# A change to a kernel

A Trainium2 kernel in Tile for eight cores. Each change is traced through the code before it is run; then its result is given, and at the end why.

## The inputs

From the reference program:

~~~python
D_MODEL = 1024
BATCH = 1
SEQ = 256
DEPTH = 1
DEC_BATCH = 1
DEC_SEQ = 512
PAST_LEN = 128
D_REC = 512
N_REC_HEADS = 8
REC_HEAD = D_REC // N_REC_HEADS
CONV_W = 4
CONV_LEFT = 2
LRU_C = 8.0
D_SGU = 512
N_SGU_HEADS = 8
SGU_HEAD = D_SGU // N_SGU_HEADS
CHUNK = 128
D_MIX = D_REC + D_SGU
D_IN = 2 * D_REC + 2 * D_SGU
N_GROUPS = 4
N_EXP_PER_GROUP = 4
N_EXPERTS = N_GROUPS * N_EXP_PER_GROUP
TOP_K = 2
D_EXPERT = 512
D_PLE = 256
EPS = 1e-6
kernel_name = "hymba_style_rglru_sgu_hiermoe_encoder"
~~~

The reference program's inputs, by name, type and shape, before any split over the cores:

~~~text
x_prompt: bfloat16 [1, 256, 1024]
x_sample: bfloat16 [1, 512, 1024]
p_prompt: bfloat16 [1, 1, 256, 256]
p_sample: bfloat16 [1, 1, 512, 256]
g_mix: bfloat16 [1, 1024]
w_in: bfloat16 [1, 1024, 2048]
conv_w: bfloat16 [1, 4, 512]
conv_b: bfloat16 [1, 512]
lru_w_a: bfloat16 [1, 2, 8, 64, 64]
lru_b_a: bfloat16 [1, 2, 512]
lru_w_x: bfloat16 [1, 2, 8, 64, 64]
lru_b_x: bfloat16 [1, 2, 512]
lru_lambda: bfloat16 [1, 2, 512]
sgu_ln_g: bfloat16 [1, 512]
sgu_ln_b: bfloat16 [1, 512]
sgu_w_s: bfloat16 [1, 8, 128, 128]
sgu_b_s: bfloat16 [1, 8, 128]
g_rec_out: bfloat16 [1, 512]
g_sgu_out: bfloat16 [1, 512]
w_out: bfloat16 [1, 1024, 1024]
g_ffn: bfloat16 [1, 1024]
w_router_group: bfloat16 [1, 1024, 4]
b_router_group: bfloat16 [1, 4]
w_router_expert: bfloat16 [1, 1024, 16]
b_router_expert: bfloat16 [1, 16]
w_exp_gate: bfloat16 [1, 16, 1024, 512]
w_exp_up: bfloat16 [1, 16, 1024, 512]
w_exp_down: bfloat16 [1, 16, 512, 1024]
g_ple: bfloat16 [1, 1024]
w_ple_gate: bfloat16 [1, 1024, 1024]
w_ple_proj: bfloat16 [1, 256, 1024]
g_final: bfloat16 [1024]
~~~

## The kernel

This version passes the check below.

~~~python
import concourse.bass as bass
import concourse.tile as tile
from concourse import mybir
from concourse.masks import make_identity
F32 = mybir.dt.float32
BF = mybir.dt.bfloat16
ALU = mybir.AluOpType
AF = mybir.ActivationFunctionType
AX = mybir.AxisListType
GROUPS = [list(range(8))]
EPS = 1e-6
W = 26
HW = W // 2
NS = 8 * W
def input_shard_spec():
    c8 = ("core_a", "core_b", "hbm")
    return {
        "p_prompt": (None, None, c8, None),
        "p_sample": (None, None, c8, None),
        "conv_w": (None, None, c8),
        "conv_b": (None, c8),
        "lru_w_a": (None, None, c8, None, None),
        "lru_b_a": (None, None, c8),
        "lru_w_x": (None, None, c8, None, None),
        "lru_b_x": (None, None, c8),
        "lru_lambda": (None, None, c8),
        "sgu_ln_g": (None, c8),
        "sgu_ln_b": (None, c8),
        "sgu_w_s": (None, c8, None, None),
        "sgu_b_s": (None, c8, None),
    }
def kernel(tc, ins, outs):
    nc = tc.nc
    from contextlib import ExitStack
    with ExitStack() as st:
        body(nc, tc, ins, outs, st)
def body(nc, tc, ins, outs, st):
    sb = st.enter_context(tc.sbuf_pool(name="sb", bufs=1))
    pp = st.enter_context(tc.psum_pool(name="ps", bufs=8))
    sgs = st.enter_context(tc.sbuf_pool(name="sgs", bufs=3))
    def ps(shape, dt=F32):
        return pp.tile(shape, dt, name="bank")
    shared = {"x_sb": "A", "fin_all": "A", "xT": "B", "z0": "B", "z1": "c1b", "zz1": "c1b", "zz2": "c2", "h": "c2",
              "tr": "c3", "hT": "c3", "ti": "c4", "y0": "c4", "av": "c5", "h2": "c5", "bv": "c6", "th": "c6",
              "dg": "c7", "vh": "c4b", "y1": "c7", "xs0": "c8", "xs1": "c6", "hg": "c9", "xr1": "c4b", "win": "c8", "junkV": "c9", "a2": "c10", "t": "c10"}
    def T(name, shape, dt=F32):
        return sb.tile(shape, dt, name=name, tag=shared.get(name, name))
    def dep(later, earlier):
        tc.add_manual_dep(later.ins, earlier.ins.name,
                          mybir.DependencyInfo(mybir.DependencyClass.Sync, mybir.DependencyReason.DATA))
    man = tc.manual_schedule()
    man.__enter__()
    x_sb = T("x_sb", [128, 6, 1024], BF)
    xs_v = ins["x_sample"][0].rearrange("(i p) d -> p i d", p=128)
    nc.sync.dma_start(x_sb[:, 0:2, :], ins["x_prompt"][0].rearrange("(i p) d -> p i d", p=128))
    nc.sync.dma_start(x_sb[:, 2:4, :], xs_v[:, 0:2, :])
    gmix = T("gmix", [128, 8], BF)
    nc.sync.dma_start(gmix[:], ins["g_mix"][0].rearrange("(k p) -> p k", p=128), allow_slow_non_contiguous=True)
    pid = nc.partition_id()
    win = T("win", [128, 8, 4, 64], BF)
    win_v = ins["w_in"][0].rearrange("(k p) n -> p k n", p=128)
    for slot, q in enumerate((0, 2, 1, 3)):
        nc.scalar.dma_start(win[:, :, slot], win_v[:, :, bass.ds(pid * 64 + q * 512, 64)])
    small = T("small", [128, 3], BF)
    ident = T("ident", [128, 128], BF)
    make_identity(nc, ident[:])
    cw = T("cw", [64, 4], BF)
    cb = T("cb", [128, 2], BF)
    cbv = ins["conv_b"][0].rearrange("(c o) -> c o", o=1)
    wa = T("wa", [128, 64], BF)
    wx = T("wx", [128, 64], BF)
    ws = T("ws", [128, 128], BF)
    lnb = T("lnb", [128, 64], BF)
    bs = T("bs", [1, 128], BF)
    nc.gpsimd.dma_start(small[:, 2:3], ins["lru_lambda"][0].rearrange("d (c o) -> (d c) o", o=1))
    nc.gpsimd.dma_start(ws[:], ins["sgu_w_s"][0, 0])
    nc.gpsimd.dma_start(lnb[:], ins["sgu_ln_b"][0:1, :].to_broadcast([128, 64]))
    nc.gpsimd.dma_start(bs[:], ins["sgu_b_s"][0])
    nc.gpsimd.dma_start(wa[:], ins["lru_w_a"][0, :, 0].rearrange("d i j -> (d i) j"))
    nc.gpsimd.dma_start(wx[:], ins["lru_w_x"][0, :, 0].rearrange("d i j -> (d i) j"))
    nc.gpsimd.dma_start(x_sb[:, 4:6, :], xs_v[:, 2:4, :])
    ones = T("ones", [128, 512], BF)
    nc.vector.memset(ones[:], 1.0)
    onesf = T("onesf", [128, 128])
    nc.vector.memset(onesf[:], 1.0)
    mhalf = T("mhalf", [128, 8])
    nc.vector.memset(mhalf[:], -0.5)
    zz1 = T("zz1", [128, 776], BF)
    nc.vector.memset(zz1[:, 0:2], 0.0)
    nc.vector.memset(zz1[:, 258:260], 0.0)
    nc.vector.memset(zz1[:, 772:773], 0.0)
    bind = T("bind", [128, 2], BF)
    nc.vector.memset(bind[:], 0.0)
    nc.vector.memset(bind[0:64, 0:1], 1.0)
    nc.vector.memset(bind[64:128, 1:2], 1.0)
    spe = T("spe", [128, 4])
    nc.scalar.activation(spe[:, 3:4], mhalf[:, 0:1], AF.Ln, scale=-2.0)
    def warm(n, rhs):
        pw = ps([128, rhs.shape[-1]])
        for i in range(n):
            nc.tensor.matmul(pw[:], ones[0:rhs.shape[0], 0:128], rhs, start=True, stop=True)
    warm(9, ones[:])
    epst = T("epst", [128, 1])
    nc.vector.memset(epst[:], EPS)
    euler = T("euler", [128, 1])
    nc.vector.memset(euler[:], 2.718281828459045)
    wout = T("wout", [128, 8, 1024], BF)
    wo_v = ins["w_out"][0].rearrange("(s r c) n -> s c r n", s=2, c=64)
    gcat = T("gcat", [128, 8], BF)
    xown = T("xown", [96, 1024], BF)
    p_sb = T("p_sb", [96, 256], BF)
    gffn = T("gffn", [96, 1024], BF)
    gplec = T("gplec", [128, 8], BF)
    gplef = T("gplef", [128, 8])
    gfin = T("gfin", [96, 1024], BF)
    wr = T("wr", [128, 8, 20], BF)
    br = T("br", [96, 20], BF)
    w1 = T("w1", [128, 2, 8, 512], BF)
    w3 = T("w3", [128, 2, 8, 512], BF)
    w2 = T("w2", [128, 2, 4, 1024], BF)
    wproj = T("wproj", [128, 2, 1024], BF)
    wple = T("wple", [128, 8, 1024], BF)
    def load_expert(dst, src, e, parts=2, after=None):
        v = ins[src][0, bass.ds(pid * 2 + e, 1)].rearrange("o (k p) n -> p (o k) n", p=128)
        n = v.shape[1] // parts
        for i in range(parts):
            d = nc.sync.dma_start(dst[:, e, i * n:i * n + n], v[:, i * n:i * n + n])
            if after is not None:
                dep(d, after)
    xT = T("xT", [128, 8, 768], BF)
    ssq = T("ssq", [128, 6])
    rs = T("rs", [128, 6])
    junkA = T("junkA", [128, 1024], BF)
    junkV = T("junkV", [128, 1024], BF)
    dg = T("dg", [128, 6, 128])
    zz2 = T("zz2", [128, 768])
    g2 = T("g2", [128, 768], BF)
    gsq = T("gsq", [128, 768], BF)
    u = T("u", [128, 768], BF)
    vt = T("vt", [128, 6, 64], BF)
    stt = T("stt", [128, 12])
    spm = T("spm", [128, 1])
    cwf = T("cwf", [64, 4])
    cbf = T("cbf", [128, 2])
    dcw = T("dcw", [64, 4, 2, 64], BF)
    halfi = T("halfi", [128, 2, 64], BF)
    hb = T("hb", [128, 2])
    spr = T("spr", [128, 1])
    wsT = T("wsT", [128, 128], BF)
    B2 = T("B2", [128, 128])
    off = (2, 260, 516)
    seqs = ((0, 256, 2), (256, 512, 260))
    xc = T("xc", [128, 768], BF)
    tr = T("tr", [128, 768])
    ti = T("ti", [128, 768])
    av = T("av", [128, 768])
    a2 = T("a2", [128, 768])
    bv = T("bv", [128, 768])
    hh_ = T("hh_", [128, 768], BF)
    yT = T("yT", [128, 8, 96], BF)
    ysl = (yT[:, :, 0:32], yT[:, :, 32:96])
    p1, p2, pS = {}, {}, {}
    def rev(t0, n):
        return slice(t0 + n - 1, t0 - 1 if t0 else None, -1)
    def own(ap, n):
        return ap.rearrange("c (s f) -> c s f", s=8)
    def transpose_x(j):
        for i in (2 * j, 2 * j + 1):
            pt = ps([128, 8, 128], BF)
            for k in range(8):
                nc.tensor.transpose(pt[:, k, :], x_sb[:, i, k * 128:(k + 1) * 128], ident[:])
            ev = nc.vector.tensor_copy(xT[:, :, i * 128:(i + 1) * 128], pt[:])
        return ev
    def sumsq(i, dve=False):
        if dve:
            nc.vector.tensor_tensor_reduce(junkV[:], x_sb[:, i, :], x_sb[:, i, :], 1.0, 0.0, ALU.mult, ALU.add, ssq[:, i:i + 1])
        else:
            nc.scalar.activation(junkA[:], x_sb[:, i, :], AF.Square, accum_out=ssq[:, i:i + 1])
    def scale_rows(j):
        js = slice(2 * j, 2 * j + 2)
        nc.vector.tensor_scalar(ssq[:, js], ssq[:, js], 1.0 / 1024, EPS, ALU.mult, ALU.add)
        nc.gpsimd.tensor_tensor(rs[:, js], ssq[:, js], mhalf[:, 0:2], ALU.pow)
    def scale_mm(j):
        S = ps([128, 256])
        for ii in range(2):
            i = 2 * j + ii
            nc.vector.tensor_scalar(dg[:, i, :], ident[:], rs[:, i:i + 1], None, ALU.mult)
            nc.tensor.matmul(S[:, ii * 128:(ii + 1) * 128], onesf[:], dg[:, i, :], start=True, stop=True)
        Ss = T("Ss%d" % (j % 2), [128, 256])
        nc.scalar.copy(Ss[:], S[:])
        pS[j] = Ss
    def z_mm(j, m):
        p = ps([128, 256])
        for k in range(8):
            nc.tensor.matmul(p[:], win[:, k, 2 * m:2 * m + 2, :].rearrange("p q c -> p (q c)"),
                             xT[:, k, j * 256:(j + 1) * 256], start=k == 0, stop=k == 7)
        (p1, p2)[m][j] = p
    def z_out(j, m):
        if m:
            cs = slice(j * 256, (j + 1) * 256)
            nc.vector.tensor_tensor(zz2[:, cs], p2[j][:], pS[j][:], ALU.mult)
            nc.scalar.activation(g2[:, cs], zz2[:, cs], AF.Gelu_apprx_tanh)
            nc.gpsimd.tensor_tensor(gsq[64:128, cs], g2[64:128, cs], g2[64:128, cs], ALU.mult)
        else:
            nc.vector.tensor_tensor(zz1[:, off[j]:off[j] + 256], p1[j][:], pS[j][:], ALU.mult)
    def gelu_u(j):
        nc.scalar.activation(u[64:128, j * 256:(j + 1) * 256], zz1[64:128, off[j]:off[j] + 256], AF.Gelu_apprx_tanh)
    def stats_mm(j):
        pst = pstat[0]
        js = slice(2 * j, 2 * j + 2)
        pv = ps([128, 2, 64], BF)
        for ii in range(2):
            ts = slice((2 * j + ii) * 128, (2 * j + ii + 1) * 128)
            nc.tensor.transpose(pv[:, ii, :], g2[64:128, ts], ident[64:128, 64:128])
            nc.tensor.matmul(pst[:, 2 * j + ii:2 * j + ii + 1], g2[64:128, ts], ones[64:128, 0:1], start=True, stop=True)
        for ii in range(2):
            i = 2 * j + ii
            nc.tensor.matmul(pst[:, 6 + i:7 + i], gsq[64:128, i * 128:(i + 1) * 128], ones[64:128, 0:1], start=True, stop=True)
        return pv
    def conv(q, c0, c1):
        t0, n, o = seqs[q]
        m = c1 - c0
        pc = ps([128, m])
        for k in range(4):
            nc.tensor.matmul(pc[:], dcw[:, k].rearrange("p a c -> p (a c)"), zz1[0:64, o - 2 + c0 + k:o - 2 + c0 + k + m],
                             start=k == 0, stop=k == 3)
        nc.scalar.activation(xc[0:64, t0 + c0:t0 + c1], pc[0:64, :], AF.Identity, bias=cbf[0:64, 0:1])
        last = t0 + n - 1 - c1
        nc.vector.tensor_scalar(xc[64:128, t0 + n - 1 - c0:last if last >= 0 else None:-1], pc[64:128, :], cbf[64:128, 0:1], None, ALU.add)
    def gates(q):
        t0, n, o = seqs[q]
        s = slice(t0, t0 + n)
        for (dst, w, b) in ((tr, wa, 0), (ti, wx, 1)):
            pr = ps([128, n])
            nc.tensor.matmul(pr[0:64, :], w[0:64, :], xc[0:64, s], start=True, stop=True)
            nc.tensor.matmul(pr[64:128, :], w[64:128, :], xc[64:128, s], start=True, stop=True)
            nc.scalar.activation(dst[:, s], pr[:], AF.Tanh, bias=hb[:, b:b + 1], scale=0.5)
        nc.vector.scalar_tensor_tensor(bv[:, s], ti[:, s], 1.0, xc[:, s], ALU.add, ALU.mult)
    def decay(q):
        t0, n, o = seqs[q]
        s = slice(t0, t0 + n)
        nc.scalar.activation(av[:, s], tr[:, s], AF.Exp, bias=spm[:], scale=spm[:])
        nc.vector.scalar_tensor_tensor(a2[:, s], av[:, s], 1.0, av[:, s], ALU.min, ALU.mult)
        nc.vector.tensor_scalar(a2[:, s], a2[:, s], 1.0, None, ALU.min)
    def root(q):
        t0, n, o = seqs[q]
        s = slice(t0, t0 + n)
        nc.scalar.activation(a2[:, s], a2[:, s], AF.Sqrt, bias=1.0, scale=-1.0)
    def scan(q):
        t0, n, o = seqs[q]
        s = slice(t0, t0 + n)
        nc.vector.tensor_tensor(bv[:, s], bv[:, s], a2[:, s], ALU.mult)
        nc.vector.tensor_tensor_scan(hh_[:, s], av[:, s], bv[:, s], 0.0, ALU.mult, ALU.add)
        ph = ps([64, n])
        nc.tensor.matmul(ph[:], halfi[:, 0, :], hh_[:, s], start=True, stop=False)
        nc.tensor.matmul(ph[:], halfi[:, 1, :], hh_[:, rev(t0, n)], start=False, stop=True)
        return ph
    def rec_out(q, ph):
        t0, n, o = seqs[q]
        nc.vector.tensor_tensor(ysl[q][0:64], own(ph[:], n), own(g2[0:64, t0:t0 + n], n), ALU.mult)
    def win_scale(slot, eng):
        eng.tensor_tensor(win[:, :, slot], win[:, :, slot], gmix[:].unsqueeze(2).to_broadcast([128, 8, 64]), ALU.mult)
    def sgu_mm(q):
        t0, n, o = seqs[q]
        pm = ps([128, n])
        for i in range(n // 128):
            nc.tensor.matmul(pm[64:128, i * 128:(i + 1) * 128], vh[:, t0 // 128 + i, :], wsT[:], start=True, stop=True)
        return pm
    def sgu_out(q, pm):
        t0, n, o = seqs[q]
        s = slice(t0, t0 + n)
        nc.vector.scalar_tensor_tensor(sgt[64:128, s].rearrange("c (i t) -> c i t", t=128),
                                       pm[64:128, :].rearrange("c (i t) -> c i t", t=128), cbf[64:128, 1:2],
                                       B2[64:128, :].unsqueeze(1).to_broadcast([64, n // 128, 128]), ALU.mult, ALU.add)
        nc.gpsimd.tensor_tensor(ysl[q][64:128], own(sgt[64:128, s], n), own(u[64:128, s], n), ALU.mult)
    sgt = T("sgt", [128, 768], BF)
    vh = T("vh", [128, 6, 64], BF)
    def recurrence_constants():
        nc.vector.tensor_copy(cwf[:], cw[:])
        nc.vector.tensor_copy(cbf[:, 0:1], cb[:, 0:1])
        nc.vector.tensor_copy(cbf[64:128, 1:2], cb[64:128, 1:2])
        for k in range(4):
            nc.vector.tensor_scalar(dcw[:, k], ident[0:64, 0:64].unsqueeze(1).to_broadcast([64, 2, 64]), cwf[:, k:k + 1], None, ALU.mult)
    def recurrence_constants2():
        nc.vector.tensor_scalar(halfi[:].rearrange("p a c -> p (a c)"), ident[:], 0.5, None, ALU.mult)
        nc.vector.tensor_scalar(hb[:], small[:, 0:2], 0.5, None, ALU.mult)
        nc.vector.tensor_scalar(spr[:], small[:, 2:3], -1.0, 0.0, ALU.mult, ALU.max)
        nc.vector.tensor_tensor(spr[:], spr[:], spe[:, 2:3], ALU.add)
        nc.vector.tensor_scalar(spm[:], spr[:], -4.0, None, ALU.mult)
    ev = transpose_x(0)
    sumsq(0)
    sumsq(1)
    for j, k in ((0, "lru_b_a"), (1, "lru_b_x")):
        dep(nc.sync.dma_start(small[:, j:j + 1], ins[k][0].rearrange("d (c o) -> (d c) o", o=1)), ev)
    nc.sync.dma_start(cw[:], ins["conv_w"][0].rearrange("k c -> c k"), allow_slow_non_contiguous=True)
    nc.sync.dma_start(cb[0:64, 0:1], cbv)
    nc.sync.dma_start(cb[64:128, 0:1], cbv)
    nc.sync.dma_start(cb[64:128, 1:2], ins["sgu_ln_g"][0].rearrange("(c o) -> c o", o=1))
    for s_ in range(2):
        for hf in range(2):
            nc.sync.dma_start(wout[s_ * 64:s_ * 64 + 64, hf * 4:hf * 4 + 4], wo_v[s_][:, hf * 4:hf * 4 + 4])
    nc.sync.dma_start(gcat[0:64, :], ins["g_rec_out"][0].rearrange("(r c) -> c r", c=64), allow_slow_non_contiguous=True)
    nc.sync.dma_start(gcat[64:128, :], ins["g_sgu_out"][0].rearrange("(r c) -> c r", c=64), allow_slow_non_contiguous=True)
    load_expert(w1, "w_exp_gate", 0)
    scale_rows(0)
    transpose_x(1)
    warm(9, ones[:])
    win_scale(0, nc.vector)
    win_scale(1, nc.vector)
    sumsq(2)
    sumsq(3)
    z_mm(0, 0)
    scale_rows(1)
    nc.vector.scalar_tensor_tensor(spe[:, 0:1], small[:, 2:3], -1.0, small[:, 2:3], ALU.mult, ALU.min)
    nc.gpsimd.tensor_tensor(spe[:, 1:2], euler[:], spe[:, 0:1], ALU.pow)
    win_scale(2, nc.vector)
    win_scale(3, nc.vector)
    z_mm(1, 0)
    nc.scalar.activation(spe[:, 2:3], spe[:, 1:2], AF.Ln, bias=1.0)
    scale_mm(0)
    z_mm(0, 1)
    recurrence_constants()
    scale_mm(1)
    z_out(0, 0)
    sumsq(4)
    sumsq(5)
    transpose_x(2)
    z_out(1, 0)
    scale_rows(2)
    z_out(0, 1)
    z_mm(1, 1)
    z_mm(2, 1)
    z_out(1, 1)
    scale_mm(2)
    conv(0, 0, 256)
    z_mm(2, 0)
    recurrence_constants2()
    gelu_u(0)
    z_out(2, 1)
    conv(1, 0, 255)
    pstat = [ps([128, 12])]
    pv0 = stats_mm(0)
    pv1 = stats_mm(1)
    z_out(2, 0)
    gates(0)
    pv2 = stats_mm(2)
    nc.vector.tensor_copy(stt[:], pstat[0][:])
    st_all = T("st_all", [128, 8, 12])
    with tc.collective(replica_groups=GROUPS, shared_outs=[st_all[:]], sems=1) as cc:
        cc.remote_dma_broadcast_einops(st_all[:], stt[:], remote_sem=cc.sems[0], repeat="R p f -> S p R f")
        cc.wait_inc(cc.sems[0], 16, acquire=[st_all[:]])
    conv(1, 255, 512)
    gelu_u(1)
    gelu_u(2)
    gcf = T("gcf", [128, 8])
    nc.vector.tensor_copy(gcf[:], gcat[:])
    pws = ps([128, 128], BF)
    nc.tensor.transpose(pws[:], ws[:], ident[:])
    for j, pv in enumerate((pv0, pv1, pv2)):
        nc.vector.tensor_copy(vt[:, 2 * j:2 * j + 2, :], pv[:])
    nc.vector.tensor_copy(wsT[:], pws[:])
    warm(2, ones[:])
    sts = T("sts", [128, 12])
    got_stats = nc.vector.tensor_reduce(sts[:], st_all[:].rearrange("p r s -> p s r"), AX.X, ALU.add)
    nc.vector.tensor_scalar(sts[:], sts[:], 1.0 / 512, None, ALU.mult)
    var = T("var", [128, 6])
    nc.vector.tensor_tensor(var[:], sts[:, 0:6], sts[:, 0:6], ALU.mult)
    nc.vector.tensor_tensor(var[:], sts[:, 6:12], var[:], ALU.subtract)
    nc.vector.tensor_scalar(var[:], var[:], 0.0, EPS, ALU.max, ALU.add)
    rstd = T("rstd", [128, 6])
    nc.gpsimd.tensor_tensor(rstd[:], var[:], mhalf[:, 0:6], ALU.pow)
    gates(1)
    pB = ps([128, 128])
    nc.tensor.matmul(pB[64:128, :], lnb[:], wsT[:], start=True, stop=False)
    nc.tensor.matmul(pB[64:128, :], ones[0:1, 0:64], bs[:], start=False, stop=True)
    nc.vector.tensor_copy(B2[64:128, :], pB[64:128, :])
    for i in range(6):
        nc.vector.tensor_scalar(vh[:, i, :], vt[:, i, :], sts[:, i:i + 1], rstd[:, i:i + 1], ALU.subtract, ALU.mult)
    decay(1)
    decay(0)
    root(1)
    root(0)
    for r in range(5):
        nc.scalar.mul(wout[:, r], wout[:, r], gcf[:, r:r + 1])
    pm0 = sgu_mm(0)
    pm1 = sgu_mm(1)
    ph1 = scan(1)
    sgu_out(0, pm0)
    sgu_out(1, pm1)
    warm(4, ones[:])
    ph0 = scan(0)
    rec_out(1, ph1)
    rec_out(0, ph0)
    utri = T("utri", [96, 96], BF)
    nc.gpsimd.memset(utri[:], 0.0)
    nc.gpsimd.affine_select(out=utri[:], in_=utri[:], compare_op=ALU.is_ge, fill=1.0, base=0,
                            pattern=[[-1, 96]], channel_multiplier=1)
    iota1 = T("iota1", [96, W], BF)
    nc.gpsimd.iota(iota1[:], [[1, W]], base=1, channel_multiplier=0, allow_small_or_imprecise_dtypes=True)
    late = [(xown[0:32, :], ins["x_prompt"][0, bass.ds(pid * 32, 32), :]),
            (xown[32:96, :], ins["x_sample"][0, bass.ds(pid * 64, 64), :]),
            (gffn[:], ins["g_ffn"][0:1, :].to_broadcast([96, 1024])),
            (wr[:, :, 0:4], ins["w_router_group"][0].rearrange("(k p) e -> p k e", p=128)),
            (wr[:, :, 4:20], ins["w_router_expert"][0].rearrange("(k p) e -> p k e", p=128)),
            (br[:, 0:4], ins["b_router_group"][0:1, :].to_broadcast([96, 4])),
            (br[:, 4:20], ins["b_router_expert"][0:1, :].to_broadcast([96, 16])),
            (p_sb[0:32, :], ins["p_prompt"][0, 0]), (p_sb[32:96, :], ins["p_sample"][0, 0])]
    for (d_, s_) in late:
        dep(nc.sync.dma_start(d_, s_, allow_slow_non_contiguous=True), got_stats)
    dep(nc.sync.dma_start(wproj[:], ins["w_ple_proj"][0].rearrange("(k p) n -> p k n", p=128)), got_stats)
    load_expert(w3, "w_exp_up", 0, after=got_stats)
    mg = T("mg", [128, 8, 96], BF)
    with tc.collective(replica_groups=GROUPS, shared_outs=[mg[:]], sems=1) as cc:
        cc.remote_dma_broadcast_einops(mg[:], yT[:], remote_sem=cc.sems[0], rearrange="R P S F -> S P R F")
        cc.wait_inc(cc.sems[0], 16, acquire=[mg[:]])
    warm(7, yT[:].rearrange("p s f -> p (s f)")[:, 0:512])
    for r in range(5, 8):
        nc.vector.tensor_scalar(wout[:, r], wout[:, r], gcf[:, r:r + 1], None, ALU.mult)
    msq = T("msq", [128, 8, 96], BF)
    got_mg = nc.vector.tensor_tensor(msq[:], mg[:], mg[:], ALU.mult)
    load_expert(w2, "w_exp_down", 0, after=got_mg)
    load_expert(w1, "w_exp_gate", 1, after=got_mg)
    h = T("h", [96, 1024])
    hg = T("hg", [96, 1024], BF)
    hgT = T("hgT", [128, 8, 96], BF)
    sq1 = T("sq1", [96, 4])
    s2 = T("s2", [96, 2])
    pab = {}
    def wout_mm(n, lo, hi):
        ns = slice(n * 256, (n + 1) * 256)
        if lo == 0:
            pab[n] = (ps([96, 256]), ps([96, 256]))
        pa, pb = pab[n]
        for r in range(lo, hi):
            nc.tensor.matmul(pa[:], mg[0:64, r, :], wout[0:64, r, ns], start=r == 0, stop=r == 7)
            nc.tensor.matmul(pb[:], mg[64:128, r, :], wout[64:128, r, ns], start=r == 0, stop=r == 7)
    def h_out(n):
        ns = slice(n * 256, (n + 1) * 256)
        pa, pb = pab[n]
        nc.vector.scalar_tensor_tensor(h[:, ns], pa[:], s2[:, 0:1], xown[:, ns], ALU.mult, ALU.add)
        nc.vector.scalar_tensor_tensor(h[:, ns], pb[:], s2[:, 1:2], h[:, ns], ALU.mult, ALU.add)
        if n == 3:
            nc.vector.tensor_tensor(hg[:, 768:896], h[:, 768:896], gffn[:, 768:896], ALU.mult)
            nc.gpsimd.tensor_tensor(hg[:, 896:1024], h[:, 896:1024], gffn[:, 896:1024], ALU.mult)
        else:
            nc.gpsimd.tensor_tensor(hg[:, ns], h[:, ns], gffn[:, ns], ALU.mult)
        nc.scalar.activation(junkA[0:96, ns], h[:, ns], AF.Square, accum_out=sq1[:, n:n + 1])
    def hg_tr(n):
        pt = ps([128, 2, 96], BF)
        for k in range(2):
            nc.tensor.transpose(pt[:, k, :], hg[:, n * 256 + k * 128:n * 256 + (k + 1) * 128], ident[0:96, 0:96])
        nc.scalar.copy(hgT[:, 2 * n:2 * n + 2, :], pt[:])
    wout_mm(0, 0, 5)
    pss = ps([96, 2])
    for r in range(8):
        nc.tensor.matmul(pss[:], msq[:, r, :], bind[:], start=r == 0, stop=r == 7)
    sm = T("sm", [96, 2])
    nc.scalar.activation(sm[:], pss[:], AF.Sqrt, bias=epst[0:96, :], scale=1.0 / 512)
    nc.vector.reciprocal(s2[:], sm[:])
    wout_mm(0, 5, 8)
    h_out(0)
    wout_mm(1, 0, 8)
    h_out(1)
    wout_mm(2, 0, 8)
    hg_tr(0)
    h_out(2)
    wout_mm(3, 0, 8)
    hg_tr(1)
    h_out(3)
    pT = T("pT", [128, 2, 96], BF)
    ppt = ps([128, 2, 96], BF)
    for k in range(2):
        nc.tensor.transpose(ppt[:, k, :], p_sb[:, k * 128:(k + 1) * 128], ident[0:96, 0:96])
    warm(1, ones[:])
    hg_tr(2)
    nc.scalar.copy(pT[:], ppt[:])
    warm(2, ones[:])
    hg_tr(3)
    def rms(sq, nm):
        m = T("m" + nm, [96, 1])
        nc.vector.tensor_reduce(m[:], sq[:], AX.X, ALU.add)
        nc.vector.tensor_scalar(m[:], m[:], 1.0 / 1024, EPS, ALU.mult, ALU.add)
        r = T("r" + nm, [96, 1])
        nc.gpsimd.tensor_tensor(r[:], m[:], mhalf[0:96, 0:1], ALU.pow)
        return r
    r1 = rms(sq1, "f")
    pl = ps([96, 20])
    for k in range(8):
        nc.tensor.matmul(pl[:], hgT[:, k, :], wr[:, k, :], start=k == 0, stop=k == 7)
    lg = T("lg", [96, 20])
    nc.vector.scalar_tensor_tensor(lg[:], pl[:], r1[:], br[:], ALU.mult, ALU.add)
    t = T("t", [96, 1024], BF)
    nc.scalar.mul(t[:], hg[:], r1[:])
    gm = T("gm", [96, 2])
    nc.vector.tensor_reduce(gm[:, 0:1], lg[:, 0:4], AX.X, ALU.max)
    pen = T("pen", [96, 4])
    nc.vector.tensor_scalar(pen[:], lg[:, 0:4], gm[:, 0:1], -1e30, ALU.is_lt, ALU.mult)
    le = T("le", [96, 16])
    nc.vector.tensor_tensor(le[:].rearrange("p (g e) -> p g e", g=4), lg[:, 4:20].rearrange("p (g e) -> p g e", g=4),
                            pen[:].unsqueeze(2).to_broadcast([96, 4, 4]), ALU.add)
    m8 = T("m8", [96, 8])
    nc.vector.max(m8[:], le[:])
    mask = T("mask", [96, 16], BF)
    nc.vector.tensor_scalar(mask[:], le[:], m8[:, 1:2], None, ALU.is_ge)
    proj = T("proj", [96, 1024])
    pj = [ps([96, 512]) for n in range(2)]
    for n in range(2):
        for k in range(2):
            nc.tensor.matmul(pj[n][:], pT[:, k, :], wproj[:, k, n * 512:(n + 1) * 512], start=k == 0, stop=k == 1)
    ppos = ps([96, 16])
    nc.tensor.matmul(ppos[:], utri[:], mask[:], start=True, stop=True)
    posm = T("posm", [96, 8, 2], BF)
    nc.vector.scalar_tensor_tensor(posm[:].rearrange("p d e -> p (d e)"), ppos[:], 1.0, mask[:], ALU.add, ALU.mult)
    pcnt = ps([1, 16])
    nc.tensor.matmul(pcnt[:], ones[0:96, 0:1], mask[:], start=True, stop=True)
    warm(2, ones[:])
    P = T("P", [96, 2, 8, W], BF)
    for e in range(2):
        nc.vector.tensor_tensor(P[:, e], iota1[:].unsqueeze(1).to_broadcast([96, 8, W]),
                                posm[:, :, e:e + 1].to_broadcast([96, 8, W]), ALU.is_equal)
    cntf = T("cntf", [1, 1])
    nc.vector.tensor_reduce(cntf[:], pcnt[:], AX.X, ALU.max)
    cnti = T("cnti", [1, 1], mybir.dt.int32)
    nc.vector.tensor_copy(cnti[:], cntf[:])
    for n in range(2):
        nc.scalar.mul(proj[:, n * 512:(n + 1) * 512], pj[n][:], 0.5)
    xr = [T("xr%d" % e, [128, 2, 8, 4, W], BF) for e in range(2)]
    with tc.collective(replica_groups=GROUPS, shared_outs=[xr[0][:], xr[1][:]], sems=3) as cc:
        for e in range(2):
            xs = T("xs%d" % e, [128, 2, 8, 4, W], BF)
            for kk in range(4):
                pg = ps([128, 2, 8, W])
                for k in range(2):
                    nc.tensor.matmul(pg[:, k].rearrange("p d w -> p (d w)"), t[:, (2 * kk + k) * 128:(2 * kk + k + 1) * 128],
                                     P[:, e].rearrange("p d w -> p (d w)"), start=True, stop=True)
                ev = nc.vector.tensor_copy if kk % 2 else nc.scalar.copy
                k2 = 2 * (kk % 2)
                ev(xs[:, kk // 2, :, k2:k2 + 2, :].rearrange("p d k w -> p k d w"), pg[:])
                if kk % 2:
                    cc.remote_dma_broadcast_einops(xr[e][:, kk // 2].rearrange("p r k w -> p r (k w)"),
                                                   xs[:, kk // 2].rearrange("p r k w -> p r (k w)"),
                                                   remote_sem=cc.sems[kk // 2 if e == 0 else 2], rearrange="R P S F -> S P R F")
        cc.wait_inc(cc.sems[0], 16, acquire=[xr[0][:, 0]])
        cc.wait_inc(cc.sems[1], 16, acquire=[xr[0][:, 1]])
        cc.wait_inc(cc.sems[2], 32, acquire=[xr[1][:]])
    warm(5, t[:, 0:512])
    count = nc.values_load(cnti[0:1, 0:1], min_val=0, max_val=96)
    gs = T("gs", [96, 1])
    es = T("es", [96, 1])
    den = T("den", [96, 1])
    nm1 = T("nm1", [96, 1])
    ge = T("ge", [96, 4])
    ex = T("ex", [96, 16])
    sx = T("sx", [96, 16])
    def gates_moe(out):
        nc.vector.tensor_scalar(gm[:, 1:2], gm[:, 0:1], -1.0, None, ALU.mult)
        nc.vector.tensor_scalar(nm1[:], m8[:, 0:1], -1.0, None, ALU.mult)
        nc.scalar.activation(ge[:], lg[:, 0:4], AF.Exp, bias=gm[:, 1:2], accum_out=gs[:])
        nc.scalar.activation(ex[:], le[:], AF.Exp, bias=nm1[:])
        nc.vector.scalar_tensor_tensor(sx[:], le[:], m8[:, 1:2], ex[:], ALU.is_ge, ALU.mult, accum_out=es[:])
        nc.vector.tensor_tensor(den[:], es[:], gs[:], ALU.mult)
        nc.vector.reciprocal(den[:], den[:])
        nc.vector.tensor_scalar(out, sx[:], den[:], None, ALU.mult)
    with tc.If(count > W):
        ovg = T("ovg", [96, 16])
        ovt = T("ovt", [96, 16])
        gates_moe(ovt[:])
        nc.vector.scalar_tensor_tensor(ovg[:], posm[:].rearrange("p d e -> p (d e)"), float(W), ovt[:], ALU.is_gt, ALU.mult)
        tT = T("tT", [128, 8, 96], BF)
        ptt = ps([128, 8, 96], BF)
        for k in range(8):
            nc.tensor.transpose(ptt[:, k, :], t[:, k * 128:(k + 1) * 128], ident[0:96, 0:96])
        nc.vector.tensor_copy(tT[:], ptt[:])
        hTf = T("hTf", [128, 4, 96], BF)
        sgf = T("sgf", [128, 96], BF)
        pf = [ps([128, 96]) for j in range(2)]
        pd = ps([96, 512])
        w13 = wple[:].rearrange("p (j k) n -> p j (k n)", j=2)
        pce = ps([1, 16])
        nc.tensor.matmul(pce[:], ones[0:96, 0:1], mask[:], start=True, stop=True)
        cnte = T("cnte", [1, 16], mybir.dt.int32)
        cntt = T("cntt", [1, 16], mybir.dt.int32)
        nc.vector.tensor_copy(cnte[:], pce[:])
        with tc.For_i(0, 16, 1) as ex_:
            here = nc.values_load(cnte[0:1, 0:1], min_val=0, max_val=96)
            with tc.If(here > W):
                for (dst, src) in ((w13[:, 0], "w_exp_gate"), (w13[:, 1], "w_exp_up"), (w2[:, 1].rearrange("p k n -> p (k n)"), "w_exp_down")):
                    v = ins[src][0, bass.ds(ex_, 1)].rearrange("o (k p) n -> p (o k) n", p=128)
                    nc.sync.dma_start(dst.rearrange("p (k n) -> p k n", k=v.shape[1]), v)
                for m in range(4):
                    for j in range(2):
                        for k in range(8):
                            nc.tensor.matmul(pf[j][:], w13[:, j, k * 512 + m * 128:k * 512 + (m + 1) * 128], tT[:, k, :], start=k == 0, stop=k == 7)
                    nc.scalar.activation(sgf[:], pf[0][:], AF.Silu)
                    nc.vector.tensor_tensor(hTf[:, m, :], sgf[:], pf[1][:], ALU.mult)
                for n in range(2):
                    for m in range(4):
                        nc.tensor.matmul(pd[:], hTf[:, m, :], w2[:, 1, m, n * 512:(n + 1) * 512], start=m == 0, stop=m == 3)
                    nc.vector.scalar_tensor_tensor(h[:, n * 512:(n + 1) * 512], pd[:], ovg[:, 0:1], h[:, n * 512:(n + 1) * 512], ALU.mult, ALU.add)
            nc.vector.tensor_copy(ovt[:], ovg[:])
            nc.vector.tensor_copy(ovg[:, 0:15], ovt[:, 1:16])
            nc.vector.tensor_copy(cntt[:], cnte[:])
            nc.vector.tensor_copy(cnte[:, 0:15], cntt[:, 1:16])
    gate = T("gate", [96, 8, 2], BF)
    gates_moe(gate[:].rearrange("p r e -> p (r e)"))
    Pg = T("Pg", [96, 2, 2, 8, HW], BF)
    PTg = T("PTg", [8 * HW, 4, 96], BF)
    for e in range(2):
        for a in range(2):
            nc.vector.tensor_tensor(Pg[:, e, a], P[:, e, :, a * HW:(a + 1) * HW], gate[:, :, e:e + 1].to_broadcast([96, 8, HW]), ALU.mult)
    hT = T("hT", [128, 2, 4, NS], BF)
    z = [T("z%d" % e, [8 * HW, 2, 2, 512], BF) for e in range(2)]
    y = [T("y%d" % e, [8 * HW, 2, 2, 512], BF) for e in range(2)]
    first = [None]
    def gate_up(e):
        xv = [xr[e][:, k // 4, :, k % 4].rearrange("p r (a b) -> p a r b", a=2) for k in range(8)]
        for m in range(4):
            pgu = ps([128, 2, NS])
            ms_ = slice(m * 128, (m + 1) * 128)
            for j, w in enumerate((w1, w3)):
                for k in range(8):
                    mm = nc.tensor.matmul(pgu[:, j, :].rearrange("p (a r b) -> p a r b", a=2, r=8), w[:, e, k, ms_], xv[k],
                                          start=k == 0, stop=k == 7)
                    first[0] = first[0] or mm
            sg = sgs.tile([128, NS], BF, name="sg")
            nc.scalar.activation(sg[:], pgu[:, 0, :], AF.Silu)
            nc.vector.tensor_tensor(hT[:, e, m, :], sg[:], pgu[:, 1, :], ALU.mult)
            if e:
                if m == 0:
                    nc.vector.tensor_copy(gplef[:], gplec[:])
                for k in (2 * m, 2 * m + 1):
                    nc.vector.tensor_scalar(wple[:, k], wple[:, k], gplef[:, k:k + 1], None, ALU.mult)
    def down(e, n):
        for a in range(2):
            py = ps([8 * HW, 512])
            for m in range(4):
                nc.tensor.matmul(py[:], hT[:, e, m, a * 8 * HW:(a + 1) * 8 * HW], w2[:, e, m, n * 512:(n + 1) * 512],
                                 start=m == 0, stop=m == 3)
            if e and n and a:
                nc.scalar.copy(y[e][:, n, a, 0:256], py[:, 0:256])
                nc.vector.tensor_copy(y[e][:, n, a, 256:512], py[:, 256:512])
            else:
                ev = nc.vector.tensor_copy if a else nc.scalar.copy
                ev(y[e][:, n, a], py[:])
    def send(cc, e, n, sem):
        cc.remote_dma_broadcast_einops(z[e][:, n].rearrange("p a f -> p (a f)"), y[e][:, n].rearrange("p a f -> p (a f)"),
                                       remote_sem=sem, rearrange="R (S w) f -> S (R w) f")
    gate_up(0)
    load_expert(w3, "w_exp_up", 1, after=first[0])
    load_expert(w2, "w_exp_down", 1, after=first[0])
    for hf in range(4):
        nc.sync.dma_start(wple[:, 2 * hf:2 * hf + 2], ins["w_ple_gate"][0].rearrange("(k p) n -> p k n", p=128)[:, 2 * hf:2 * hf + 2])
    nc.sync.dma_start(gplec[:], ins["g_ple"][0].rearrange("(k p) -> p k", p=128), allow_slow_non_contiguous=True)
    nc.sync.dma_start(gfin[:], ins["g_final"].rearrange("(o n) -> o n", o=1).to_broadcast([96, 1024]))
    ptg = ps([8 * HW, 4, 96], BF)
    for e in range(2):
        for a in range(2):
            nc.tensor.transpose(ptg[:, 2 * e + a, :], Pg[:, e, a].rearrange("p d b -> p (d b)"), ident[0:96, 0:96])
    nc.vector.tensor_copy(PTg[:], ptg[:])
    with tc.collective(replica_groups=GROUPS, shared_outs=[z[0][:]], sems=1) as cc:
        for n in range(2):
            down(0, n)
            send(cc, 0, n, cc.sems[0])
        cc.wait_inc(cc.sems[0], 32, acquire=[z[0][:]])
    gate_up(1)
    with tc.collective(replica_groups=GROUPS, shared_outs=[z[1][:]], sems=2) as cc:
        for n in range(2):
            down(1, n)
            send(cc, 1, n, cc.sems[n])
        for n in range(2):
            cc.wait_inc(cc.sems[n], 16, acquire=[z[1][:, n]])
    h2 = T("h2", [96, 1024])
    t2T = T("t2T", [128, 8, 96], BF)
    sq2 = T("sq2", [96, 4])
    pc0 = [ps([96, 512]) for n in range(2)]
    pq = [ps([96, 512]) for n in range(2)]
    h2b = T("h2b", [96, 1024], BF)
    def combine(e, n):
        for a in range(2):
            nc.tensor.matmul(pc0[n][:], PTg[:, 2 * e + a, :], z[e][:, n, a], start=(e == 0 and a == 0), stop=(e == 1 and a == 1))
    def h2_out(q):
        qs = slice(q * 256, (q + 1) * 256)
        nc.vector.tensor_tensor(h2b[:, qs], h[:, qs], pc0[q // 2][:, (q % 2) * 256:(q % 2 + 1) * 256], ALU.add)
    def h2_full(n):
        ns = slice(n * 512, (n + 1) * 512)
        nc.vector.tensor_tensor(h2[:, ns], h[:, ns], pc0[n][:], ALU.add)
    def t2_tr(q):
        qs = slice(q * 256, (q + 1) * 256)
        pt = ps([128, 2, 96], BF)
        for k in range(2):
            nc.tensor.transpose(pt[:, k, :], h2b[:, q * 256 + k * 128:q * 256 + (k + 1) * 128], ident[0:96, 0:96])
        nc.scalar.copy(t2T[:, 2 * q:2 * q + 2, :], pt[:])
        nc.scalar.activation(junkA[0:96, qs], h2b[:, qs], AF.Square, accum_out=sq2[:, q:q + 1])
    def ple_mm(n, k0, k1):
        for k in range(k0, k1):
            nc.tensor.matmul(pq[n][:], t2T[:, k, :], wple[:, k, n * 512:(n + 1) * 512], start=k == 0, stop=k == 7)
    combine(0, 0)
    combine(0, 1)
    combine(1, 0)
    h2_out(0)
    h2_out(1)
    warm(2, ones[:, 0:256])
    t2_tr(0)
    t2_tr(1)
    ple_mm(0, 0, 2)
    combine(1, 1)
    h2_out(2)
    h2_out(3)
    h2_full(0)
    ple_mm(0, 2, 4)
    ple_mm(1, 0, 2)
    t2_tr(2)
    ple_mm(1, 2, 4)
    t2_tr(3)
    ple_mm(0, 4, 8)
    ple_mm(1, 4, 8)
    r2 = rms(sq2, "p")
    r2h = T("r2h", [96, 1])
    nc.vector.tensor_scalar(r2h[:], r2[:], 0.5, None, ALU.mult)
    h2_full(1)
    th = T("th", [96, 1024])
    sq3 = T("sq3", [96, 4])
    fin = T("fin", [96, 4, 256], BF)
    fin_all = T("fin_all", [96, 8, 1024], BF)
    r_all = T("r_all", [96, 8])
    with tc.collective(replica_groups=GROUPS, shared_outs=[fin_all[:], r_all[:]], sems=2) as cc:
        qsl = [slice(q * 256, (q + 1) * 256) for q in range(4)]
        for q in range(4):
            qs = qsl[q]
            nc.scalar.activation(th[:, qs], pq[q // 2][:, (q % 2) * 256:(q % 2 + 1) * 256], AF.Tanh, scale=r2h[:])
            nc.vector.scalar_tensor_tensor(th[:, qs], th[:, qs], 1.0, proj[:, qs], ALU.add, ALU.mult)
            nc.vector.tensor_tensor(h2[:, qs], h2[:, qs], th[:, qs], ALU.add)
            (nc.vector if q == 3 else nc.gpsimd).tensor_tensor(fin[:, q], h2[:, qs], gfin[:, qs], ALU.mult)
            cc.remote_dma_broadcast_einops(fin_all[:, :, qs], fin[:, q], remote_sem=cc.sems[0], repeat="R p f -> S p R f")
            if q:
                nc.scalar.activation(junkA[0:96, qsl[q - 1]], h2[:, qsl[q - 1]], AF.Square, accum_out=sq3[:, q - 1:q])
        nc.scalar.activation(junkA[0:96, qsl[3]], h2[:, qsl[3]], AF.Square, accum_out=sq3[:, 3:4])
        r3 = rms(sq3, "o")
        cc.remote_dma_broadcast_einops(r_all[:], r3[:], remote_sem=cc.sems[1], repeat="R p f -> S p (R f)")
        cc.wait_inc(cc.sems[0], 64, acquire=[fin_all[:]])
        cc.wait_inc(cc.sems[1], 16, acquire=[r_all[:]])
    o0 = outs[0][0].rearrange("(r p) d -> p r d", p=32)
    o1 = outs[1][0].rearrange("(r p) d -> p r d", p=64)
    for (r0, n) in ((0, 1), (1, 1), (2, 2), (4, 2), (6, 2)):
        for r in range(r0, r0 + n):
            nc.vector.tensor_scalar(fin_all[:, r], fin_all[:, r], r_all[:, r:r + 1], None, ALU.mult)
        nc.sync.dma_start(o1[:, r0:r0 + n], fin_all[32:96, r0:r0 + n])
        nc.scalar.dma_start(o0[:, r0:r0 + n], fin_all[0:32, r0:r0 + n])
    man.__exit__(None, None, None)
~~~

## The check

Each version is built for the chip and then run in the instruction-level simulator with its race detector on. The run must end, and the outputs must be finite and agree with the reference within bounds. A version can fail by a data race, a semaphore race, a deadlock, NaN or inf, wrong values, a read of memory that it has not written, or a refusal by the build. The simulator fills memory that was never written with NaN and refuses most reads of bytes that still belong to an earlier tile. Tile gives a tile its slot at its first write; tiles of one tag take their slots in the order in which the code first writes them, while other ready work may be reordered; a deadlock over slots is found when the kernel is built. The race detector takes semaphore waits and drains, with what follows from them, as order. Queue order serves between TensorE's matmuls and transposes, except in the row-tile case below; on another engine it does not order a compute instruction's write after an earlier compute instruction's read, whatever the distance. It also counts as data races, when nothing orders them, two engines on one PSUM bank and 32-partition quadrant, reads included; two matmuls from different row tiles of one tiling mode into one bank and quadrant; and two Pool instructions in which different Q7 cores both read or both write the same 16 partitions, the cores being counted from each operand's start partition. A wait on an engine's compute instruction covers its earlier compute instructions. Most reads of SBUF or PSUM bytes last written under another tensor's name are refused, padding included.

## Change 1, to the kernel above

~~~diff
--- before.py
+++ after.py
@@ -93,6 +93,10 @@
     nc.vector.memset(bind[:], 0.0)
     nc.vector.memset(bind[0:64, 0:1], 1.0)
     nc.vector.memset(bind[64:128, 1:2], 1.0)
+    bo = T("bo", [128, 128], BF)
+    nc.gpsimd.memset(bo[:], 0.0)
+    nc.gpsimd.memset(bo[0:64, 0:64], 1.0)
+    nc.gpsimd.memset(bo[64:128, 64:128], 1.0)
     spe = T("spe", [128, 4])
     nc.scalar.activation(spe[:, 3:4], mhalf[:, 0:1], AF.Ln, scale=-2.0)
     def warm(n, rhs):
@@ -413,11 +417,15 @@
     with tc.collective(replica_groups=GROUPS, shared_outs=[mg[:]], sems=1) as cc:
         cc.remote_dma_broadcast_einops(mg[:], yT[:], remote_sem=cc.sems[0], rearrange="R P S F -> S P R F")
         cc.wait_inc(cc.sems[0], 16, acquire=[mg[:]])
-    warm(7, yT[:].rearrange("p s f -> p (s f)")[:, 0:512])
+    warm(6, yT[:].rearrange("p s f -> p (s f)")[:, 0:512])
+    ph_ = [None, None] + [ps([96, 256]) for n in range(2)]
+    for n in (2, 3):
+        nc.tensor.matmul(ph_[n][:], ident[0:96, 0:96], xown[:, n * 256:(n + 1) * 256], start=True, stop=False)
     for r in range(5, 8):
         nc.vector.tensor_scalar(wout[:, r], wout[:, r], gcf[:, r:r + 1], None, ALU.mult)
     msq = T("msq", [128, 8, 96], BF)
-    got_mg = nc.vector.tensor_tensor(msq[:], mg[:], mg[:], ALU.mult)
+    for r in (0, 4):
+        got_mg = nc.vector.tensor_tensor(msq[:, r:r + 4], mg[:, r:r + 4], mg[:, r:r + 4], ALU.mult)
     load_expert(w2, "w_exp_down", 0, after=got_mg)
     load_expert(w1, "w_exp_gate", 1, after=got_mg)
     h = T("h", [96, 1024])
@@ -434,39 +442,61 @@
         for r in range(lo, hi):
             nc.tensor.matmul(pa[:], mg[0:64, r, :], wout[0:64, r, ns], start=r == 0, stop=r == 7)
             nc.tensor.matmul(pb[:], mg[64:128, r, :], wout[64:128, r, ns], start=r == 0, stop=r == 7)
+    s2b = T("s2b", [128, 96])
+    mgs = T("mgs", [128, 8, 96], BF)
+    hp = T("hp", [96, 512])
+    def square(n, src):
+        nc.scalar.activation(junkA[0:96, n * 256:(n + 1) * 256], src, AF.Square, accum_out=sq1[:, n:n + 1])
+    def h_half(n):
+        ns = slice(n * 256, (n + 1) * 256)
+        pa, pb = pab[n]
+        nc.scalar.activation(hp[:, ns], pa[:], AF.Copy, scale=s2[:, 0:1])
+        nc.gpsimd.tensor_tensor(hp[:, ns], hp[:, ns], xown[:, ns], ALU.add)
     def h_out(n):
         ns = slice(n * 256, (n + 1) * 256)
-        pa, pb = pab[n]
-        nc.vector.scalar_tensor_tensor(h[:, ns], pa[:], s2[:, 0:1], xown[:, ns], ALU.mult, ALU.add)
-        nc.vector.scalar_tensor_tensor(h[:, ns], pb[:], s2[:, 1:2], h[:, ns], ALU.mult, ALU.add)
-        if n == 3:
-            nc.vector.tensor_tensor(hg[:, 768:896], h[:, 768:896], gffn[:, 768:896], ALU.mult)
-            nc.gpsimd.tensor_tensor(hg[:, 896:1024], h[:, 896:1024], gffn[:, 896:1024], ALU.mult)
-        else:
-            nc.gpsimd.tensor_tensor(hg[:, ns], h[:, ns], gffn[:, ns], ALU.mult)
-        nc.scalar.activation(junkA[0:96, ns], h[:, ns], AF.Square, accum_out=sq1[:, n:n + 1])
+        nc.vector.scalar_tensor_tensor(h[:, ns], pab[n][1][:], s2[:, 1:2], hp[:, ns], ALU.mult, ALU.add)
+        nc.gpsimd.tensor_tensor(hg[:, ns], h[:, ns], gffn[:, ns], ALU.mult)
+        square(n, h[:, ns])
+    def wout_scaled(n):
+        for r in range(8):
+            nc.tensor.matmul(ph_[n][:], mgs[:, r, :], wout[:, r, n * 256:(n + 1) * 256], start=False, stop=r == 7)
+    def h_scaled(n):
+        ns = slice(n * 256, (n + 1) * 256)
+        nc.vector.tensor_tensor(hg[:, ns], ph_[n][:], gffn[:, ns], ALU.mult)
+        square(n, ph_[n][:])
+    def h_copy(n):
+        nc.scalar.copy(h[:, n * 256:(n + 1) * 256], ph_[n][:])
     def hg_tr(n):
         pt = ps([128, 2, 96], BF)
         for k in range(2):
             nc.tensor.transpose(pt[:, k, :], hg[:, n * 256 + k * 128:n * 256 + (k + 1) * 128], ident[0:96, 0:96])
         nc.scalar.copy(hgT[:, 2 * n:2 * n + 2, :], pt[:])
-    wout_mm(0, 0, 5)
+    pssb = ps([128, 96])
     pss = ps([96, 2])
     for r in range(8):
+        nc.tensor.matmul(pssb[:], bo[:], msq[:, r, :], start=r == 0, stop=r == 7)
+    for r in range(8):
         nc.tensor.matmul(pss[:], msq[:, r, :], bind[:], start=r == 0, stop=r == 7)
+    smb = T("smb", [128, 96])
     sm = T("sm", [96, 2])
+    nc.scalar.activation(smb[:], pssb[:], AF.Sqrt, bias=epst[:], scale=1.0 / 512)
     nc.scalar.activation(sm[:], pss[:], AF.Sqrt, bias=epst[0:96, :], scale=1.0 / 512)
+    nc.vector.reciprocal(s2b[:], smb[:])
     nc.vector.reciprocal(s2[:], sm[:])
-    wout_mm(0, 5, 8)
+    for r in range(0, 8, 2):
+        nc.vector.tensor_tensor(mgs[:, r:r + 2], mg[:, r:r + 2], s2b[:].unsqueeze(1).to_broadcast([128, 2, 96]), ALU.mult)
+    wout_mm(0, 0, 8)
+    h_half(0)
+    wout_mm(1, 0, 8)
+    h_half(1)
     h_out(0)
-    wout_mm(1, 0, 8)
+    wout_scaled(2)
     h_out(1)
-    wout_mm(2, 0, 8)
     hg_tr(0)
-    h_out(2)
-    wout_mm(3, 0, 8)
+    wout_scaled(3)
+    h_scaled(2)
     hg_tr(1)
-    h_out(3)
+    h_scaled(3)
     pT = T("pT", [128, 2, 96], BF)
     ppt = ps([128, 2, 96], BF)
     for k in range(2):
@@ -474,8 +504,9 @@
     warm(1, ones[:])
     hg_tr(2)
     nc.scalar.copy(pT[:], ppt[:])
-    warm(2, ones[:])
     hg_tr(3)
+    h_copy(2)
+    h_copy(3)
     def rms(sq, nm):
         m = T("m" + nm, [96, 1])
         nc.vector.tensor_reduce(m[:], sq[:], AX.X, ALU.add)
~~~

### Trace

1. The diff in order, without judgement.
 - New `bo` [128,128] BF, own tag, filled by three `nc.gpsimd.memset` calls.
 - `warm(7…)` becomes `warm(6…)`. Two PSUM tiles `ph_[2]` and `ph_[3]` are opened with `ident.T @ xown`, `stop=False`.
 - `msq` is squared in two halves, and `got_mg` is the second.
 - New tiles `s2b` [128,96] F32, `mgs` [128,8,96] BF, `hp` [96,512] F32 and later `smb` [128,96] F32, all with own tags in pool `sb`.
 - `h_out` is split into `h_half`/`h_out` for n = 0, 1. `wout_scaled`/`h_scaled`/`h_copy` serve n = 2, 3.
 - `pssb` is a new PSUM tile. `mgs` is written in four pieces. One `warm(2, …)` is removed, and two `h_copy` calls are added after `hg_tr(3)`.

2. `bo`: `memset(bo[:], 0.0)` and then `memset(bo[64:128, 64:128], 1.0)`. Could two Q7 cores write the same partitions unordered? The first starts at partition 0, so core 4 writes partitions 64–79. The third starts at 64, so by the check's count core 0 writes them. The Trainium skill says consecutive Pool instructions are no barrier between cores. The two writes overlap in one tile, and Tile tracks such write-after-write pairs and generates the semaphores. The printed code does not show whether that wait is emitted inside one queue, so this stays a possible race.

3. PSUM slots, pool `ps`, 8 banks. First writes run: `ph_[2]`, `ph_[3]`, `pssb`, `pss`, `pa0`, `pb0`, `pa1`, `pb1`. That is exactly eight. The ninth is the `pt` of `hg_tr(0)`. Does it wait for `ph_[2]`, whose last reader `h_copy(2)` comes later on ScalarE? Slots come from the free pool. `pssb` had its last read in the `smb` activation and `pss` in `sm`, both written earlier, so banks are free. The next `pt`, `ppt` and `warm(1)` find `pa0`, `pb0`, `pa1` and `pb1` released after `h_half` and `h_out`. No cycle follows.

4. Accumulation in `ph_[2]`: the identity matmul starts the bank with `start=True`. `wout_scaled` adds r = 0…7 with `start=False` and stops at r = 7. No other group lies in that bank, so its bits stay set. Operands are [128,96] and [128,256], K = 128. The identity matmul uses K = 96 from partition 0. Output is 256 fp32 columns, half a bank. This closes.

5. Values: `pssb = bo.T @ msq` gives each half's sum over 64 channels and eight r, replicated over its 64 partitions. Then `s2b = 1/sqrt(sum/512 + EPS)` per (half, token), and `mgs = mg * s2b` uses the right half. `ph_` equals `xown + scaled sum`, which is h. `h_scaled` multiplies it by `gffn`, `square` fills `sq1[:, 2:4]`, and `h_copy` writes h columns 512:1024 before the later reads of `h`. For n = 0, 1, `hp` columns 0:512 fit its width, and `h_out` adds `pb*s2[:,1]`. The algebra agrees.

6. Engine legality: `h_half`'s Pool add reads `hp` and `xown`, both SBUF. The Pool multiply reads `h` and `gffn`. `h_scaled` gives VectorE one PSUM input. `AF.Copy` takes a [P,1] scale. ScalarE and VectorE both read `ph_[n]`; Tile serialises same-bank pairs within a tensor. `xown` is filled by the `late` DMAs before its read. These close.

7. SBUF space. Growth per partition: `bo` 256, `s2b` 384, `mgs` 1536, `hp` 2048, `smb` 384, total 4608 bytes. No buffer is removed. Is there room? Rounding to 32 bytes, the shared tags first: A 16384 (`fin_all`), B 12288, seven of 4096 (c1b, c2, c4, c5, c6, c7, c8) 28672, c3 and c4b 3328 each, c9 2048, c10 3072. Sum 69120.

8. Weights: `wout`, `w1`, `w3`, `w2`, `wple` at 16384 each and `wproj` 4096 make 86016; running 155136. From `gmix` to `euler` (`ones` 1024, `onesf` 512, `ident` 256, the small ones): 2976, running 158112. `gcat`, `xown`, `p_sb`, `gffn`, `gplec`, `gplef`, `gfin`, `wr`, `br`: 7136, running 165248.

9. `ssq` through `B2` (`junkA` 2048; `g2`, `gsq`, `u` 1536 each; `vt` 768; `dcw` 1024; the rest): 9760, running 175008. `xc`, `hh_`, `yT`, `sgt` 1536 each and `Ss0`, `Ss1` 1024 each: 8192, running 183200. `st_all` through `pT`, with `mg`, `msq`, `hgT` 1536 each: 5888, running 189088.

10. Router and dispatch (`proj` 4096, `xr0` 3328, `P` 832, small ones): 8992, running 198080. Overflow tiles: 2752, running 200832. `gate`, `Pg`, `PTg`: 1632, running 202464. From `t2T` to `ro` (`t2T` 1536, `h2b` 2048, `fin` 2048, small ones): 5888, running 208352. Pool `sgs`: 3 × 416 = 1248. Total before the change: 209600 bytes.

11. The Trainium skill gives 224 KiB active less 16 KiB of descriptor scratch, about 208 KiB, or 212992 bytes. The passing version fits with 3392 to spare. After the change, 209600 + 4608 = 214208, which is 1216 bytes over. Does the 32-byte rounding decide it? Rounding contributes about 980 bytes, so even unrounded the sum is near 213230, still above. Every new name falls through `shared.get(name, name)` to its own tag with `bufs=1`, so none shares a slot. A [96,512] tile still takes its bytes on all 128 partitions. The suspicion stays open and leads to a refusal for lack of space.

12. Remaining places: `load_expert(..., after=got_mg)` now hangs on the second `msq` half, and VectorE is FIFO, so nothing weakens. The removed `warm(2)` carried no data. Neither adds a fault.

13. Weighing: the Pool memset overlap of step 2 is only possible and would need a running kernel. The space excess of steps 7–11 is met while the kernel is built, on every schedule, with the limit's "about" as the one uncertainty. The forecast is that the build finds no space in SBUF for the five new tiles.

Verdict before the run: the build refuses it (chance of passing: 20 in 100).

### Result

The version was refused by the build.

~~~text
ValueError: Not enough space for pool "sb" with 207.96875 kb per partition, max_allocated=0 in MemoryType.SB. There was 207.8740234375 kb per partition left
Pool allocated at kernel.py:45
~~~

## Trying a fix

Steps 7–11 found this. `sb` asks 207.96875 kb, 212960 bytes; with 1248 for `sgs` that is step 11's 214208. The space left is 212863 bytes, so 1345 must go. `hp` gives 2048 by sharing `c7`, idle between `dg` and `y1`.

~~~diff
--- before.py
+++ after.py
@@ -43,5 +43,5 @@
     shared = {"x_sb": "A", "fin_all": "A", "xT": "B", "z0": "B", "z1": "c1b", "zz1": "c1b", "zz2": "c2", "h": "c2",
               "tr": "c3", "hT": "c3", "ti": "c4", "y0": "c4", "av": "c5", "h2": "c5", "bv": "c6", "th": "c6",
-              "dg": "c7", "vh": "c4b", "y1": "c7", "xs0": "c8", "xs1": "c6", "hg": "c9", "xr1": "c4b", "win": "c8", "junkV": "c9", "a2": "c10", "t": "c10"}
+              "dg": "c7", "hp": "c7", "vh": "c4b", "y1": "c7", "xs0": "c8", "xs1": "c6", "hg": "c9", "xr1": "c4b", "win": "c8", "junkV": "c9", "a2": "c10", "t": "c10"}
     def T(name, shape, dt=F32):
         return sb.tile(shape, dt, name=name, tag=shared.get(name, name))
~~~

`sb` falls to 210912 bytes and both pools to 212160, 703 below the limit. First writes on `c7` run `dg`, `hp`, `y1`; `dg` ends in `scale_mm(2)` and `hp` in `h_out(1)`, so no slot cycle arises, and each half of `hp` is written before it is read. The hidden risks are the overlapping Pool memsets of `bo`, if no wait parts them, and the extra bf16 rounding of `mgs` before the router. Chance of passing: 72 in 100.

The patched version passed the check.

The run confirms that `hp` on `c7` brings the pools inside the limit, that the slots raise no deadlock, and that the outputs stay within bounds, though nothing was run on a chip. The patch cures the fault and keeps every part of the change; it ties `hp` to `dg` and `y1`. By the code, `mgs` could instead share with `gsq`, 1536 bytes each and last read in `stats_mm(2)`; no run tested that.

## Why change 1 failed

The summed tags of a `bufs=1` pool, each as wide as its widest tile, must fit the bytes left per partition, and `sgs` needs room as well. The message gives the bytes asked for `sb` and the bytes left. The skill page gives only about 208 KiB. Before the change `sb` asked for 4608 bytes less and stayed within the limit.

On a chip. The build refuses this version, so no program exists and nothing reaches a chip.

The trace in hindsight. Steps 7 to 11 decided it. The `sb` part of their sum is exact to the byte.

Step 11, "3392 to spare": with 212863 bytes left, 209600 leaves 3263.

Step 11, "1216 bytes over": this counts `sgs` against 212992. The refusal is for `sb` alone, 97 bytes over.

The limit used rested on the "about 208 KiB" of the skill page, 129 bytes above the message's figure.

The refusal settles the open doubt of step 11. It does not settle step 2's possible Pool race, but the patched version keeps those `memset` lines and the check reports none there.

To carry over. When a change adds tiles under tags of their own to a nearly full pool, sum the pool in bytes, widest tile per tag times `bufs`; then look for an existing tag, best one at least as wide, whose tiles are dead while the new tile lives.
